# A change to a kernel

A Trainium2 kernel in raw Bass. Each change is traced through the code before it is run; then its result is given, and at the end why.

## The inputs

From the reference program:

~~~python
D_MODEL = 1024
BATCH = 1
SEQ = 512
DEPTH = 2
DEC_BATCH = 8
DEC_SEQ = 4
PAST_LEN = 2048
PAGE_SIZE = 128
F32 = jnp.float32
BRANCH_WIDTH = D_MODEL // 2
N_BRANCH = 4
A_HEAD_DIM = 64
A_HEADS = BRANCH_WIDTH // A_HEAD_DIM
A_KV_HEADS = A_HEADS // 2
IDX_HEADS = 8
IDX_DIM = 64
TOPK_MAX = 256
Q_BLOCK = 128
R_HEADS = 4
R_DK = BRANCH_WIDTH // R_HEADS
R_DV = BRANCH_WIDTH // R_HEADS
R_CHUNK = 128
ROPE_BASE = 10000.0
H_HEADS = 4
H_DK = 128
H_DV = BRANCH_WIDTH // H_HEADS
H_CHUNK = 64
MIN_FORGET = 1e-30
M_HEAD_DIM = 64
M_HEADS = BRANCH_WIDTH // M_HEAD_DIM
M_INNER = M_HEADS * M_HEAD_DIM
M_GROUPS = 2
M_STATE = 128
M_CONV = 4
M_CHUNK = 128
M_CONV_DIM = M_INNER + 2 * M_GROUPS * M_STATE
D_FF = -(-8 * D_MODEL // (3 * 256)) * 256
RMS_EPS = 1e-6
GN_EPS = 1e-6
MASK_VALUE = -1e30
SPLIT_POINTS = tuple(sum(SPLIT_SIZES[:i + 1]) for i in range(len(SPLIT_SIZES) - 1))
D_IN = sum(SPLIT_SIZES)
kernel_name = 'hybrid_dsa_retnet_hgrn2_mamba2_step'
~~~

The reference program's inputs, by name, type and shape:

~~~text
x_prompt: float32 [1, 512, 1024]
x_sample: float32 [8, 4, 1024]
cache_k: float32 [2, 160, 128, 4, 64]
cache_v: float32 [2, 160, 128, 4, 64]
cache_kidx: float32 [2, 160, 128, 64]
state_ret: float32 [2, 8, 4, 128, 128]
state_hgrn: float32 [2, 8, 4, 128, 128]
state_ssm: float32 [2, 8, 8, 64, 128]
state_conv: float32 [2, 8, 3, 1024]
page_table: int32 [8, 16]
norm1_g: float32 [2, 1024]
w_in: float32 [2, 1024, 11344]
q_norm_g: float32 [2, 64]
k_norm_g: float32 [2, 64]
lb_param: float32 [2, 512]
hgrn_norm_g: float32 [2, 128]
A_log: float32 [2, 8]
dt_bias: float32 [2, 8]
D_skip: float32 [2, 8]
conv_w: float32 [2, 4, 1024]
conv_b: float32 [2, 1024]
ssm_norm_g: float32 [2, 512]
w_branch: float32 [2, 4, 512, 1024]
w_out: float32 [2, 1024, 1024]
norm2_g: float32 [2, 1024]
w_gu: float32 [2, 1024, 5632]
w_down: float32 [2, 2816, 1024]
~~~

## The kernel

This version passes the check below. Parts that the changes do not touch are left out, as marked.

~~~python
from contextlib import ExitStack
import numpy as np
import concourse.bass as bass
from concourse import mybir
ALU = mybir.AluOpType
ACT = mybir.ActivationFunctionType
F32 = mybir.dt.float32
I32 = mybir.dt.int32
AX = mybir.AxisListType.X
P = 128
DM = 1024
SEQ = 512
DEPTH = 2
NB = 8
TS = 4
NS = NB * TS
# ... lines 17 to 35 left out
for _n, _w in (("ident", 128), ("ones", 128), ("after", 128), ("tri", 128), ("lv_sum", 7 * 128), ("tri_s", 32), ("after_s", 32),
               ("seqhot", 8), ("qmask", 256), ("lv_mask", 6 * 32), ("lns", 1), ("rdec", 4 * 128), ("rq", 4), ("rk", 4), ("rdec_s", 4 * 32), ("rq_s", 4),
               ("rk_s", 4), ("cos", 5 * 64), ("sin", 5 * 64), ("neg", 128), ("neg_s", 32), ("eps", 1),
               ("rep", 2 * 128), ("wsel", 2 * NS), ("hsel", 8), ("sum4", NS), ("block", 1), ("rk_ht", 1)):
# ... lines 40 to 43 left out
def constants():
# ... lines 45 to 59 left out
    put("seqhot", (t[:, None] // TS) == np.arange(NB)[None])
# ... lines 61 to 107 left out
    put("hsel", (r[:, None] // TS) % 8 == np.arange(8)[None])
# ... lines 109 to 115 left out
def trunk(nc, inp, out):
    es = ExitStack()
    with es:
        sems, stage_sems, stage_stack, group = {}, {}, [None], [None]
        group_sems = {}
        def S(name):
            if name in LAYER_SEMS:
                if name not in sems:
                    sems[name] = es.enter_context(nc.semaphore(name))
                return sems[name]
            if group[0] is not None:
                own, lent = group_sems[group[0]], group_sems.get({"d": "a", "f": "b"}.get(group[0]), {})
                if name not in own:
                    own[name] = list(lent.values())[len(own)] if len(own) < len(lent) else es.enter_context(nc.semaphore(name))
                return own[name]
            if name not in stage_sems:
                stage_sems[name] = stage_stack[0].enter_context(nc.semaphore(name))
            return stage_sems[name]
# ... lines 134 to 180 left out
        def bc(ap, axis, n):
            u = ap.unsqueeze(axis)
            shape = list(u.shape)
            shape[axis] = n
            return u.broadcast_to(shape)
# ... lines 186 to 200 left out
        ps = [es.enter_context(nc.psum_tensor(f"ps{i}", [P, 512], F32)) for i in range(8)]
# ... lines 202 to 205 left out
        def K(name):
            return cst[:, C[name][0]:C[name][0] + C[name][1]]
        ident, ones, tri, after = K("ident"), K("ones"), K("tri"), K("after")
        eps = K("eps")
# ... lines 210 to 257 left out
        J = {name: i for i, (name, _, _) in enumerate(jobs)}
# ... lines 259 to 262 left out
        def stream(sp, upto, l):
            for j in range(issued[0], min(upto, len(jobs))):
# ... lines 265 to 278 left out
                elif name[:2] == "wo":
                    src = inp["w_out"][lay].rearrange("o (c p) n -> p (o c) n", p=P)[:, :, at * 512:at * 512 + 512]
                    sp.dma_start(dst, src).then_inc(S(f"weights_in{j % 2}"), 16)
                elif name[:2] == "gu":
# ... lines 283 to 286 left out
                elif name[:2] == "dn":
# ... lines 288 to 291 left out
                elif name == "ikiw":
# ... lines 293 to 367 left out
        def take_act(act, k):
# ... lines 369 to 379 left out
            elif name == "akv" and in_strips(k):
# ... lines 381 to 383 left out
            elif name == "aq":
                ins = act.activation(keep_at["qn"][0:m, at, :], bank[0:m, :], ACT.Copy)
            elif name == "akv":
                act.activation(keep_at["kn"][0:m, at, :], bank[0:m, 0:256], ACT.Copy)
                ins = act.activation(keep_at["vn"][0:m, at, :], bank[0:m, 256:512], ACT.Copy)
            elif name == "iq":
                ins = act.activation(keep_at["iqT"][:, at // P, t], bank[:, 0:HALF], ACT.Copy)
            elif name == "ikiw":
# ... lines 392 to 395 left out
            elif name[:4] == "gate":
# ... lines 397 to 406 left out
            else:
# ... lines 408 to 415 left out
                elif name == "c0":
# ... lines 417 to 479 left out
        def take_to(who, eng, upto):
            for k in range(done[who], upto):
                if who == "act" and table[k][0][:4] == "gate" and table[k][5] == "act":
                    last = [i for i in range(k) if table[i][5] == "dve" and
                            table[i][0][3:] == table[k][0][5:]]
                    if last:
                        eng.wait_ge(S("taken_dve"), taken_by(last[-1])[1])
# ... lines 487 to 493 left out
        class Share:
            def __init__(self, last, weights):
                self.a = {w: starts_at[0] for w in ("pe", "act", "dve")}
                self.a0, self.b = starts_at[0], starts[END[last]]
                self.cum = np.cumsum(weights) / np.sum(weights)
                self.p = {"pe": 0, "act": 0, "dve": 0}
                self.last = last
# ... lines 501 to 505 left out
            def end(self, who, eng):
                assert self.p[who] in (0, len(self.cum)) or who == "dve", (who, self.p[who], len(self.cum))
                finish_to(who, eng, self.last)
        starts_at = [0]
        def prologue():
            ar = Arena(arena, 0, AN)
            xnat = ar.take(5, DM)
            with nc.Block() as block:
# ... lines 514 to 536 left out
                def _(act):
# ... lines 538 to 542 left out
                    act.activation(lbt[:, :], lbt[:, :], ACT.Exp).then_inc(S("lb_exp"), 1)
                @block.vector
                def _(dve):
# ... lines 546 to 549 left out
                    vch.link(dve, dve.tensor_scalar(rows_at[:, :], rows_at[:, :], 32.0, K("block"), ALU.mult, ALU.add))
# ... lines 551 to 585 left out
        def rms_act(act, nth):
# ... lines 587 to 590 left out
            act.activation(rstd, rstd, ACT.Exp, scale=-0.5).then_inc(S(f"rstd_ready{nth}"), 1)
# ... lines 592 to 607 left out
        def stage_a(l):
# ... lines 609 to 655 left out
            with Part("a_turn", "a", 1) as a_turn:
                @a_turn.vector
                def _(dve):
                    for a, nh, ss, g, sem in ((qn, 8, ssq, gq, "q"), (kn, 4, ssk, gk, "k")):
# ... lines 660 to 664 left out
                        vch.link(dve, dve.tensor_tensor(a2, a2, bc(ss, 2, 64), ALU.mult))
                        dve.tensor_tensor(a2, a2, bc(g, 1, 5 * nh), ALU.mult).then_inc(S(sem + "_normed"), 1)
# ... lines 667 to 671 left out
                def _(act):
                    for i, ss in enumerate((ssq, ssk)):
                        act.wait_ge(S("qk_sq"), i + 1)
                        ach.link(act, act.activation(ss, ss, ACT.Ln, bias=eps, scale=1.0 / 64))
                        act.activation(ss, ss, ACT.Exp, scale=-0.5).then_inc(S("qk_rstd"), 1)
# ... lines 677 to 689 left out
                def _(pe):
# ... lines 691 to 694 left out
                    for g in range(10):
# ... lines 696 to 705 left out
                        for i, (t0, m) in enumerate(tiles):
                            if g < 4:
                                src = qn[0:m, i, g * P:g * P + P]
                            elif g < 8:
# ... lines 710 to 740 left out
            with Part("a_attend", "a", 2) as a_attend:
# ... lines 742 to 745 left out
                def _(pe):
                    share.point("pe", pe)
                    a_attend.enter("pe", pe)
                    for i in range(NT):
                        L = (i + 1) * P
                        q0 = i * P
                        for hp in range(4):
                            if hp >= 2:
                                pe.wait_ge(S("idx_relu"), 8 * i + 2 * hp - 2)
                            elif i:
# ... lines 756 to 798 left out
                def _(act):
                    share.point("act", act)
                    for i in range(NT):
# ... lines 802 to 811 left out
                        def probs(h):
# ... lines 813 to 816 left out
                            act.activation(Pr[:, n % 2, 0:L], St[:, n % 2, 0:L], ACT.Exp, bias=mx[:, n % 2, 0:1],
# ... lines 818 to 838 left out
                def _(dve):
                    for i in range(NT):
# ... lines 841 to 850 left out
                        vch.link(dve, dve.tensor_tensor(score[:, L - P:L], score[:, L - P:L], K("neg"), ALU.add))
                        topk(dve, score[:, 0:L], work[:, 0:L], bias[:, 0:L], m8, TOPK_P if L > TOPK_P else L)
                        vch.link(dve, dve.tensor_tensor(bias[:, L - P:L], bias[:, L - P:L], K("neg"), ALU.add))
# ... lines 854 to 879 left out
        def stage_a_sample(l, idx_at, keep, vn, kTs, iwn, qT, ikT, iqT):
# ... lines 881 to 914 left out
            with Part("a_sample", "a", 3, ("pe", "pool")) as a_sample:
# ... lines 916 to 919 left out
                def _(pool):
# ... lines 921 to 938 left out
                    for q in range(1, 64):
                        if 6 <= q < 38:
                            pool.wait_ge(S("k_turned"), 2 * (q - 6) + 2)
                        elif q >= 38:
# ... lines 943 to 950 left out
                def _(pe):
                    share.point("pe", pe)
                    a_sample.enter("pe", pe)
                    for g in range(2):
                        mm = pe.matmul(ps[4][:, g * 8:g * 8 + 8], K("rep")[0:NS, g * P:g * P + P], iwn[0:NS, 4, :])
# ... lines 956 to 1027 left out
                    for u in range(10):
# ... lines 1029 to 1032 left out
                        pe.matmul(ps[4 + u % 2][:, 0:w], K("rep")[0:NS, g * P:g * P + P], score[0:NS, c * 512:c * 512 + w]).then_inc(S("bias_spread"), 1)
# ... lines 1034 to 1064 left out
                    for b in range(NB):
                        for j in range(2):
                            mm = pe.matmul(ps[0][:, j * 256 + b * 32:j * 256 + b * 32 + 32], Os[:, b, j * P:j * P + P], K("sum4"))
# ... lines 1068 to 1070 left out
                def _(act):
# ... lines 1072 to 1103 left out
                    for g in range(2):
                        act.wait_ge(S("smax_ready"), g + 1)
                        act.activation(St[:, g, :], St[:, g, :], ACT.Exp, bias=mx[:, g:g + 1], accum_out=sm[:, g:g + 1]).then_inc(S("sexp_ready"), 1)
# ... lines 1107 to 1126 left out
                def _(dve):
# ... lines 1128 to 1134 left out
                    for g in range(2):
                        vch.link(dve, dve.tensor_tensor(w8[:, g, :], ps[4][:, g * 8:g * 8 + 8], K("hsel"), ALU.mult))
                        vch.link(dve, dve.tensor_reduce(wcol[:, g:g + 1], w8[:, g, :], AX, ALU.add))
                        ins = dve.tensor_scalar(WS[:, g, :], K("wsel")[:, g * NS:g * NS + NS], wcol[:, g:g + 1], None, ALU.mult)
# ... lines 1139 to 1154 left out
                    vch.link(dve, dve.tensor_tensor(score[0:NS, PAST:LK], score[0:NS, PAST:LK], K("neg_s")[0:NS], ALU.add))
                    topk(dve, score[0:NS], score[0:NS], score[0:NS], m8, TOPK_S)
                    dve.tensor_tensor(score[0:NS, PAST:LK], score[0:NS, PAST:LK], K("neg_s")[0:NS], ALU.add).then_inc(S("bias_ready"), 1)
# ... lines 1158 to 1179 left out
        def stage_retention(l):
# ... lines 1181 to 1199 left out
            with Part("retention", "b", 4) as retention:
                @retention.tensor
                def _(pe):
# ... lines 1203 to 1212 left out
                    for i, (t0, m) in enumerate(tiles):
                        last = i == 4
# ... lines 1215 to 1223 left out
                        if not last:
# ... lines 1225 to 1247 left out
                        if not last:
# ... lines 1249 to 1263 left out
                        if not last:
# ... lines 1265 to 1267 left out
                def _(act):
# ... lines 1269 to 1276 left out
                    for i, (t0, m) in enumerate(tiles):
# ... lines 1278 to 1285 left out
                        act.activation(r, r, ACT.Exp, scale=-0.5).then_inc(S("b_rstd"), 1)
# ... lines 1287 to 1292 left out
                def _(dve):
                    hv = lambda a, m: a[0:m, :].rearrange("p (h d) -> p h d", h=4)
                    L = vch.link
                    def rotate(i):
                        m = tiles[i][1]
                        last = i == 4
                        dve.wait_ge(S(f"b_tile_in{i % 2}"), 16 * (i // 2 + 1))
                        cs = bc(K("cos").rearrange("p (t f) -> p t f", t=5)[0:m, i, :], 1, 4)
                        sn = bc(K("sin").rearrange("p (t f) -> p t f", t=5)[0:m, i, :], 1, 4)
# ... lines 1302 to 1311 left out
                        L(dve, dve.tensor_tensor(hv(qr, m), hv(qr, m), bc(K("rq_s" if last else "rq")[0:m], 2, P), ALU.mult))
                        dve.tensor_tensor(hv(kd[i % 2], m), hv(kr, m), bc(K("rk_s" if last else "rk")[0:m], 2, P), ALU.mult).then_inc(S("b_qk_ready"), 1)
                    share.point("dve", dve)
                    rotate(0)
                    for i, (t0, m) in enumerate(tiles):
                        last = i == 4
                        share.point("dve", dve)
                        dve.wait_ge(S("b_scores"), i + 1)
                        dve.tensor_tensor(A[0:m, 0:4 * m], ps[2][0:m, 0:4 * m], K("rdec_s" if last else "rdec")[0:m], ALU.mult).then_inc(S("b_weights"), 1)
                        share.point("dve", dve)
                        if last:
                            dve.wait_ge(S("b_turn_taken"), i + 1)
                            msk = K("qmask").rearrange("p (b t) -> p b t", b=NB)
                            dve.tensor_tensor(qm.rearrange("p b (h t) -> p b h t", h=4), bc(qT[:, 0:P].rearrange("p (h t) -> p h t", h=4), 1, NB),
                                              bc(msk, 2, 4), ALU.mult).then_inc(S("b_q_masked"), 1)
                            dve.wait_ge(S("b_rows_in"), 16 * 8)
                            dve.tensor_tensor(Vx, bc(v_ht, 1, NB), bc(K("hsel"), 2, P), ALU.mult).then_inc(S("b_v_spread"), 1)
                            dve.wait_ge(S("b_k_turned"), 1)
                            dve.tensor_scalar(kds, ps[4][:, 0:P], K("rk_ht"), None, ALU.mult).then_inc(S("b_kd"), 1)
# ... lines 1331 to 1344 left out
                        nh = 1 if last else 4
# ... lines 1346 to 1351 left out
                        L(dve, dve.tensor_tensor(y, o, bc(mean, 2, P), ALU.subtract))
# ... lines 1353 to 1356 left out
                        L(dve, dve.tensor_tensor(y, y, bc(sq, 2, P), ALU.mult))
                        dve.tensor_tensor(t2[:, 0:nh * P], t2[:, 0:nh * P], g_ht if last else g(i), ALU.mult).then_inc(S("b_y"), 1)
                        share.point("dve", dve)
                        if last:
# ... lines 1361 to 1399 left out
        def stage_hgrn(l):
# ... lines 1401 to 1422 left out
            dec = Es[:, 384:416].rearrange("p (h b) -> p b h", h=4)
# ... lines 1424 to 1432 left out
            lvz = K("lv_sum").rearrange("p (l t) -> p l t", l=7)
            mask = K("lv_mask").rearrange("p (s n) -> p s n", s=6)
            share = Share("wb11", [5] + [3, 3, 4, 4, 4, 3] * 4 + [3, 3, 4, 4, 4])
            with Part("hgrn", "c", 5) as hgrn:
                @hgrn.gpsimd
                def _(pool):
                    pool.memset(A, 0.0).then_inc(S("c_A_zero"), 1)
                    for i in range(4):
# ... lines 1441 to 1443 left out
                        pool.tensor_tensor(g4, g4, bc(ghg, 1, 4), ALU.mult).then_inc(S("c_gain"), 1)
# ... lines 1445 to 1449 left out
                    for half in range(2):
                        for h in range(4):
                            s0 = S0[:, half * 4:half * 4 + 4, h, :]
                            pool.tensor_tensor(s0, s0, bc(dec[:, half * 4:half * 4 + 4, h], 2, P), ALU.mult).then_inc(S("c_state_decayed"), 1)
                @hgrn.tensor
                def _(pe):
# ... lines 1456 to 1509 left out
                    def start_rows():
# ... lines 1511 to 1514 left out
                        for h in range(4):
                            mm = pe.matmul(ps[5][h * NS:h * NS + NS, 0:P], K("after_s")[0:NS], sf(4)[0:NS, h * P:h * P + P])
                        mm.then_inc(S("c_aft"), 1)
                        for h in range(4):
                            w = sf(4)[0:NS, h * P:h * P + P]
                            pe.matmul(ps[0][:, h * 96:h * 96 + 32], w, K("tri_s")[0:NS])
                            pe.matmul(ps[0][:, h * 96 + 32:h * 96 + 96].rearrange("p (s t) -> p s t", s=2), w, lvz[0:NS, 0:2, 0:NS])
                            mm = pe.matmul(ps[0][:, 384 + h * NB:384 + h * NB + NB], w, K("seqhot")[0:NS])
# ... lines 1523 to 1587 left out
                def _(act):
# ... lines 1589 to 1593 left out
                    def take_start(i):
# ... lines 1595 to 1601 left out
                        act.activation(kd[i % 2], ps[5][:, :], ACT.Exp).then_inc(S("c_kexp"), 1)
                    def decays(i, h):
# ... lines 1604 to 1607 left out
                        for half in range(2):
                            act.wait_ge(S("c_z"), 2 * (4 * i + h) + half + 1)
                            act.activation(E[hp][:, h % 2, 4 * half:4 * half + 4].rearrange("p s t -> p (s t)"), ps[(0, 5)[half]][:, :], ACT.Exp).then_inc(S("c_e"), 1)
# ... lines 1611 to 1619 left out
                    for i in range(4):
# ... lines 1621 to 1631 left out
                        else:
# ... lines 1633 to 1636 left out
                            act.activation(kds, ps[5][:, 0:P], ACT.Exp).then_inc(S("c_kexp"), 1)
                            act.wait_ge(S("c_z"), 33)
                            act.wait_ge(S("c_x"), 8)
                            act.activation(Es, ps[0][:, 0:416], ACT.Exp).then_inc(S("c_es"), 1)
# ... lines 1641 to 1649 left out
                        act.activation(sm[:, 1, :], sm[:, 1, :], ACT.Exp, scale=-0.5, bias=K("lns")).then_inc(S("c_rstd"), 1)
# ... lines 1651 to 1663 left out
                    act.activation(sm[:, 1, 0:1], sm[:, 1, 0:1], ACT.Exp, scale=-0.5, bias=K("lns")).then_inc(S("c_rstd"), 1)
# ... lines 1665 to 1671 left out
                def _(dve):
# ... lines 1673 to 1720 left out
                    for i in range(4):
# ... lines 1722 to 1731 left out
                        dve.tensor_tensor(Dm[:, 0:4], ps[1][:, :].rearrange("p (s h n) -> p s h n", s=4, h=4), bc(mask[:, 0:4], 2, 4), ALU.mult)
                        L(dve, dve.tensor_tensor(Dm[:, 4:6], ps[2][:, 0:256].rearrange("p (s h n) -> p s h n", s=2, h=4), bc(mask[:, 4:6], 2, 4), ALU.mult))
# ... lines 1734 to 1784 left out
                    msk = K("qmask").rearrange("p (b t) -> p b t", b=NB)
                    dve.tensor_tensor(qm.rearrange("p b (h t) -> p b h t", h=4), bc(QDs, 1, NB), bc(msk, 2, 4), ALU.mult).then_inc(S("c_q_masked"), 1)
# ... lines 1787 to 1789 left out
                    L(dve, dve.tensor_tensor(Dm[0:NS, 0:3], ps[1][0:NS, 0:384].rearrange("p (s h n) -> p s h n", s=3, h=4), bc(mask[0:NS, 0:3], 2, 4), ALU.mult))
                    dve.wait_ge(S("c_out"), 4)
                    dve.tensor_reduce(As[0:NS], Dm[0:NS, 0:3].rearrange("p s h n -> p h n s"), AX, ALU.add).then_inc(S("c_A"), 1)
                    dve.tensor_tensor(Vx, bc(v_ht, 1, NB), bc(K("hsel"), 2, P), ALU.mult).then_inc(S("c_v_spread"), 1)
# ... lines 1794 to 1808 left out
                def _(sp):
                    last = J["wb11"]
                    for i in range(1, 4):
# ... lines 1812 to 1819 left out
                        if i >= 2:
                            stream(sp, last + i - 2, l)
# ... lines 1822 to 1827 left out
                    stream(sp, last + 1, l)
                    sp.wait_ge(S("c_sp"), 4)
                    sp.dma_start(out["hgrn_prompt"][lay].rearrange("o b h d e -> d (o b h) e"), Sp).then_inc(S("hgrn_stored"), 16)
                    stream(sp, last + 3, l)
        def stage_ssm(l):
# ... lines 1833 to 1849 left out
            with Part("conv", "d", 6) as conv:
# ... lines 1851 to 1854 left out
                def _(dve):
# ... lines 1856 to 1861 left out
                    L(dve, dve.tensor_tensor(ut, dt, bc(dtb, 1, 5), ALU.add))
# ... lines 1863 to 1866 left out
                    dve.scalar_tensor_tensor(a, dt, -1.0, bc(ea, 1, 5), ALU.mult, ALU.mult).then_inc(S("a_ready"), 1)
# ... lines 1868 to 1882 left out
                def _(act):
# ... lines 1884 to 1890 left out
                    act.activation(ea, alog, ACT.Exp)
                    ach.link(act, act.activation(au, au, ACT.Exp, scale=-1.0))
# ... lines 1893 to 1898 left out
                        act.activation(xc[:, c, SEQ:T], accs[:, c % 2, :], ACT.Silu).then_inc(S("conv_taken"), 1)
                        share_c.point("act", act)
                    share_c.end("act", act)
                    act.wait_ge(S("conv_state_turned"), 1)
                    for half in range(2):
                        act.activation(cp[0:3, half * 512:half * 512 + 512], ps[half][0:3, :], ACT.Copy)
                        ins = act.activation(cs[0:24, half * 512:half * 512 + 512], ps[2 + half][0:24, :], ACT.Copy)
                    ins.then_inc(S("conv_state_ready"), 1)
                @conv.tensor
                def _(pe):
                    share_c.point("pe", pe)
                    conv.enter("pe", pe)
                    pe.wait_ge(S("conv_in"), 16)
                    for c in range(8):
                        mm = pe.transpose(ps[4][:, c * 24:c * 24 + 24], cst_in[0:24, c * P:c * P + P], ident[0:24, 0:24])
                    mm.then_inc(S("conv_in_turned"), 1)
                    for c in range(8):
                        share_c.point("pe", pe)
                    share_c.end("pe", pe)
                    pe.wait_ge(S("conv_in_taken"), 1)
                    pe.wait_ge(S("a_ready"), 1)
                    for i in range(4):
                        for n, w in enumerate((tri, after, ones)):
                            pe.matmul(ps[4][:, 256 + i * 24 + n * 8:256 + i * 24 + n * 8 + 8], w, a[:, i, :])
                    for n, w in enumerate((K("tri_s"), K("after_s"))):
                        pe.matmul(ps[4][0:NS, 352 + n * 8:352 + n * 8 + 8], w[0:NS], a[0:NS, 4, :])
                    pe.wait_ge(S("tail_ready"), 1)
                    pe.wait_ge(S("d_in"), 16 * 3)
                    for c in range(8):
                        at = c % 4 * P
                        pe.transpose(ps[c // 4][0:3, at:at + P], raw[:, c, SEQ:SEQ + 3], ident)
                        mm = pe.transpose(ps[2 + c // 4][0:24, at:at + P], tail[:, c, :], ident)
                    mm.then_inc(S("conv_state_turned"), 1)
                @conv.sync
                def _(sp):
                    for w in range(4):
                        sp.wait_ge(S(f"spilled{w}"), spilled_by("xbc1", w))
                    sp.dma_start(xT[:, 0:4, :], saved_x[:, 0:4, :]).then_inc(S("x_left_back"), 16)
                    sp.dma_start(cst_in[0:24, :], inp["state_conv"][lay].rearrange("o b j n -> (o b j) n")).then_inc(S("conv_in"), 16)
                    sp.dma_start(xs_in, spill_x[:, SEQ:T].rearrange("(c p) t -> p c t", p=P)).then_inc(S("d_in"), 16)
                    sp.wait_ge(S("d_padded"), 1)
                    for half in range(2):
                        sp.dma_start(raw[:, half * 4:half * 4 + 4, 3:SEQ + 3],
                                     spill_x[half * 512:half * 512 + 512, 0:SEQ].rearrange("(c p) t -> p c t", p=P)).then_inc(S("d_in"), 16)
                    S0 = arena[:, 2 * 4 * 512:2 * 4 * 512 + NB * 4 * P].rearrange("p (b h e) -> p (b h) e", b=NB, h=4)
                    sp.dma_start(out["hgrn_sample"][lay].rearrange("o b h d e -> d (o b h) e"), S0).then_inc(S("hgrn_stored"), 16)
                    stream(sp, J["wb21"] + 1, l)
                    sp.wait_ge(S("conv_state_ready"), 1)
                    sp.dma_start(out["conv_prompt"][lay].rearrange("o b j n -> (o b j) n"), cp[0:3, :]).then_inc(S("conv_stored"), 16)
                    sp.dma_start(out["conv_sample"][lay].rearrange("o b j n -> (o b j) n"), cs[0:24, :]).then_inc(S("conv_stored"), 16)
            ar = Arena(arena, keep, ANB)
            z = ar.take(2, 512)
            h0 = Arena(brT_, 0, 8 * T).take(NB, 4, P)
            AW, W = ar.take(8 * P), ar.take(8 * P)
            xn2, xw, hp, y = ar.take(2, 512), ar.take(512), ar.take(512), ar.take(512)
            t_x = AW[:, 512:1024]
            Bn2 = ar.take(2, 256)
            ecs = ar.take(5, 3, 8)
            wt = ar.take(8)
            ss = ar.take(2)
            dec = ar.take(4, NB)
            t = xw
            hs = (W[:, 0:512], AW[:, 0:512])
            CM = W[:, 512:1024].rearrange("p (g b t) -> p g b t", g=2, b=NB)
            Bx = AW.rearrange("p (b s) -> p b s", b=NB)
            qt = xn2[:, 1, 0:258]
            xw_qt = xn2[:, 1, 384:512]
            added = (0, 1, 4, 3)
            def load_state(sp):
                for b in range(0, NB, 2):
                    sp.dma_start(h0[:, b:b + 2].rearrange("p b q s -> p (b q) s"),
                                 inp["state_ssm"][lay, b:b + 2].rearrange("o b (q x) p s -> (x p) (o b q) s", x=2)).then_inc(S("ssm_in"), 16)
            share = Share("gate31", [5, 2] + [2, 2, 2, 2, 1] * 5)
            job0 = J["gate31"] - 1
            with Part("scan", "d", 7) as scan:
                @scan.gpsimd
# ... lines 1975 to 1982 stand in the diff
                @scan.sync
                def _(sp):
                    for i, (t0, m) in enumerate(tiles):
                        if i >= 2:
                            sp.wait_ge(S("d_y"), i - 1)
                        sp.dma_start(z[0:m, i % 2, :], spill[8, t0:t0 + m, :]).then_inc(S(f"z_in{i % 2}"), 16)
                        if i == 1:
                            load_state(sp)
                        if i >= 2:
                            stream(sp, min(job0 + i - 1, job0 + 2), l)
                    stream(sp, job0 + 4, l)
                    sp.wait_ge(S("ssm_new"), 8)
                    sp.dma_start(out["ssm_sample"][lay].rearrange("o b (q x) p s -> (x p) (o b q) s", x=2), h0.rearrange("p b q s -> p (b q) s")).then_inc(S("ssm_stored"), 16)
                    sp.wait_ge(S("ssm_prompt_ready"), 1)
                    sp.dma_start(out["ssm_prompt"][lay].rearrange("o b (q x) p s -> (x p) (o b q) s", x=2), hp.rearrange("p (q s) -> p q s", q=4)).then_inc(S("ssm_stored"), 16)
                    stream(sp, J["wo0"] + 1, l)
                    sp.wait_ge(S("taken_dve"), taken_by(END["wb31"] - 1)[1])
                    sp.dma_start(xT[:, 4:8, :], saved_x[:, 4:8, :]).then_inc(S("x_back"), 16)
                    stream(sp, J["wo1"] + 1, l)
                    sp.wait_ge(S("ssm_stored"), 32)
                @scan.tensor
                def _(pe):
                    def front(i):
                        t0, m = tiles[i]
                        for c in range(4):
                            pe.transpose(ps[0][0:m, c * P:c * P + P], xc[:, c, t0:t0 + m], ident)
                        for c in range(2):
                            pe.transpose(ps[1][0:m, c * P:c * P + P], xc[:, 4 + c, t0:t0 + m], ident)
                        for c in range(2):
                            mm = pe.matmul(ps[1][0:m, 256 + c * m:256 + c * m + m], xc[:, 4 + c, t0:t0 + m], xc[:, 6 + c, t0:t0 + m])
                        mm.then_inc(S("d_turned"), 1)
                    share.point("pe", pe)
                    scan.enter("pe", pe)
                    front(0)
                    share.point("pe", pe)
                    for i, (t0, m) in enumerate(tiles):
                        Bn = Bn2[:, i % 2]
                        last = i == 4
                        triu, aft = (K("tri_s")[0:NS], K("after_s")[0:NS]) if last else (tri, after)
                        if last:
                            pe.wait_ge(S("ssm_prompt_ready"), 1)
                        if i == 0:
                            pe.wait_ge(S("d_decays"), 1)
                        pe.wait_ge(S("d_segs"), i + 1)
                        for h in range(8):
                            mm = pe.matmul(ps[3 + h // 4][0:m, h % 4 * m:h % 4 * m + m], AW[0:m, h * m:h * m + m], triu)
                        mm.then_inc(S("d_seg_sums"), 1)
                        share.point("pe", pe)
                        share.point("pe", pe)
                        pe.wait_ge(S("d_weights"), i + 1)
                        if i >= 1:
                            pe.wait_ge(S("d_y_taken"), i)
                        for h in range(8):
                            mm = pe.matmul(ps[5][0:m, h * 64:h * 64 + 64], W[0:m, h * m:h * m + m], t_x[0:m, h * 64:h * 64 + 64])
                        if not last:
                            for gg in range(2):
                                if i > 0:
                                    pe.matmul(ps[3][0:m, gg * 256:gg * 256 + 256], xc[:, 6 + gg, t0:t0 + m], hp[:, gg * 256:gg * 256 + 256])
                                mm = pe.matmul(ps[4][:, gg * 256:gg * 256 + 256], Bn[0:m, gg * P:gg * P + P], xw[0:m, gg * 256:gg * 256 + 256])
                            mm.then_inc(S("d_out"), 1)
                            front(i + 1)
                        else:
                            mm.then_inc(S("d_out"), 1)
                            for q in range(4):
                                r = slice(q * NS, q * NS + NS)
# ... lines 2048 to 2053 stand in the diff
                                if b >= 2:
                                    pe.wait_ge(S("hs_taken"), b - 1)
                                for qq in range(4):
                                    mm = pe.transpose(ps[1 + b % 2 * 3][:, qq * P:qq * P + P], h0[:, b, qq, :], ident)
                                mm.then_inc(S("hs_turned"), 1)
                            turn_state(0)
                            pe.wait_ge(S("c_masked"), 1)
                            for b in range(NB):
                                if b < NB - 1:
                                    turn_state(b + 1)
                                pe.wait_ge(S("hs_taken"), b + 1)
                                for gg in range(2):
# ... lines 2066 to 2075 stand in the diff
                        for c in range(4):
                            mm = pe.transpose(ps[5][:, c * m:c * m + m], y[0:m, c * P:c * P + P], ident[0:m, 0:m])
                        mm.then_inc(S("d_y_turned"), 1)
                        if last:
                            pe.wait_ge(S("b_spread"), 1)
                            pe.wait_ge(S("ssm_decays"), 1)
                            for half in range(2):
                                for q in range(4):
                                    if half:
                                        pe.wait_ge(S("ssm_new"), q + 1)
                                    r = slice(q * NS, q * NS + NS)
                                    pe.matmul(ps[added[q]][:, :], xw_qt[r], Bx[r, half * 4:half * 4 + 4, :].rearrange("p b s -> p (b s)")).then_inc(S("ssm_add"), 1)
                                if half == 0:
                                    share.point("pe", pe)
                        else:
                            share.point("pe", pe)
                        if i == 3:
                            for qq in range(4):
                                mm = pe.transpose(ps[4][:, qq * P:qq * P + P], hp[:, qq * P:qq * P + P], ident)
                            mm.then_inc(S("hp_turned"), 1)
                    share.end("pe", pe)
                    pe.wait_ge(S("d_y_taken"), 5)
                    finish_to("pe", pe, "wb31")
                @scan.scalar
                def _(act):
                    def take_front(i):
                        m = tiles[i][1]
                        act.wait_ge(S("d_turned"), i + 1)
                        act.activation(xn2[0:m, i % 2, :], ps[0][0:m, :], ACT.Copy)
                        act.activation(Bn2[0:m, i % 2, :], ps[1][0:m, 0:256], ACT.Copy).then_inc(S("d_taken"), 1)
                    act.preload_act_table_set(LN_EXP)
                    act.activation(ecs[:, 0:4].rearrange("p i k h -> p (i k h)"), ps[4][:, 256:352], ACT.Exp)
                    act.activation(ecs[0:NS, 4, 0:2].rearrange("p k h -> p (k h)"), ps[4][0:NS, 352:368], ACT.Exp).then_inc(S("d_decays"), 1)
                    share.point("act", act)
                    take_front(0)
                    share.point("act", act)
                    for i, (t0, m) in enumerate(tiles):
                        last = i == 4
                        act.wait_ge(S("d_seg_sums"), i + 1)
                        for half in range(2):
                            ins = act.activation(W[0:m, half * 4 * m:half * 4 * m + 4 * m], ps[3 + half][0:m, 0:4 * m], ACT.Exp)
                        ins.then_inc(S("d_seg_exp"), 1)
                        share.point("act", act)
                        share.point("act", act)
                        if last:
# ... lines 2121 to 2133 stand in the diff
                        act.wait_ge(S("d_sq"), i + 1)
                        ach.link(act, act.activation(ss[0:m, :], ss[0:m, :], ACT.Ln, bias=eps[0:m], scale=1.0 / 256))
                        act.activation(ss[0:m, :], ss[0:m, :], ACT.Exp, scale=-0.5).then_inc(S("d_rstd"), 1)
                        share.point("act", act)
                        act.wait_ge(S("d_y_turned"), i + 1)
                        if i == 0:
                            act.wait_ge(S("conv_stored"), 32)
                        act.activation(brT[:, 12:16, t0:t0 + m], ps[5][:, 0:4 * m].rearrange("p (c t) -> p c t", c=4), ACT.Copy).then_inc(S("d_y_taken"), 1)
                        share.point("act", act)
                        if i == 3:
                            act.wait_ge(S("hp_turned"), 1)
                            act.activation(hp[:, :], ps[4][:, :], ACT.Copy).then_inc(S("ssm_prompt_ready"), 1)
                    share.end("act", act)
                    finish_to("act", act, "wb31")
                @scan.vector
                def _(dve):
                    L = vch.link
                    def v3(x, m, k):
                        return x[0:m].rearrange("p (k d) -> p k d", k=k)
                    def segments(i):
                        m = tiles[i][1]
                        aft = K("after_s")[0:NS] if i == 4 else after
                        dve.tensor_tensor(AW[0:m, 0:8 * m].rearrange("p (h n) -> p h n", h=8), bc(aft, 1, 8), bc(a[0:m, i, :], 2, m), ALU.mult).then_inc(S("d_segs"), 1)
                    share.point("dve", dve)
                    segments(0)
                    share.point("dve", dve)
                    for i, (t0, m) in enumerate(tiles):
                        last = i == 4
                        triu = K("tri_s")[0:NS] if last else tri
                        xn, Bn, ec = xn2[:, i % 2], Bn2[:, i % 2], ecs[:, i]
                        dve.wait_ge(S("d_taken"), i + 1)
                        cbm = ps[1][0:m, 256:256 + 2 * m].rearrange("p (g n) -> p g n", g=2)
                        L(dve, dve.tensor_tensor(v3(y, m, 1)[:, 0, 0:2 * m].rearrange("p (g n) -> p g n", g=2), cbm, bc(triu, 1, 2), ALU.mult))
                        L(dve, dve.tensor_tensor(wt[0:m, :], ec[0:m, 1, :], dt[0:m, i, :], ALU.mult))
                        L(dve, dve.tensor_tensor(v3(xw, m, 8), v3(xn, m, 8), bc(wt[0:m, :], 2, 64), ALU.mult))
                        dve.wait_ge(S("d_seg_exp"), i + 1)
                        L(dve, dve.tensor_tensor(v3(t_x, m, 8), v3(xn, m, 8), bc(dt[0:m, i, :], 2, 64), ALU.mult))
                        dve.tensor_tensor(W[0:m, 0:8 * m].rearrange("p (g h n) -> p g h n", g=2, h=4), W[0:m, 0:8 * m].rearrange("p (g h n) -> p g h n", g=2, h=4),
# ... lines 2172 to 2211 stand in the diff
                                for q in range(4):
                                    n = 4 * half + q
                                    dve.wait_ge(S("ssm_add"), n + 1)
                                    dve.wait_ge(S("ssm_decayed"), n + 1)
                                    st = h0[:, half * 4:half * 4 + 4, q, :]
                                    dve.tensor_tensor(st, st, ps[added[q]][:, :].rearrange("p (b s) -> p b s", b=4), ALU.add).then_inc(S("ssm_new"), 1)
                                if half == 0:
                                    share.point("dve", dve)
                        else:
                            share.point("dve", dve)
                    share.end("dve", dve)
                    finish_to("dve", dve, "wb31")
        def stage_ff(l):
            ff = Arena(arena, 0, AN - 4 * T).take(FC, T)
            ff_end = FC * T
            rest = Arena(arena, ff_end, AN - 4 * T)
            br = Arena(brT_, T, 16 * T)
            t_gu = br.take(3, 4, HALF)
            s_wo = Arena(brT_, T, 16 * T).take(2, 3, 4, P)
            t_wo = Arena(brT_, 7 * T, 16 * T).take(3, 4, HALF)
            t_dn = [br.take(3, 6, HALF), Arena(hT_, 0, KC * T).take(3, 5, HALF)]
            s_gu = [Arena(arena, ff_end, AN - 4 * T).take(3, 4, P), Arena(stage, 0, 4 * 512).take(3, 4, P)]
            s_first = Arena(brT_, 13 * T, 16 * T).take(3, 4, P)
            s_dn = [rest.take(3, 6, P), Arena(brT_, T, 16 * T).take(3, 6, P)]
            part_of = [[sg[:, u + 2 * b, h * HALF:h * HALF + HALF] for u in range(2) for h in range(2)] for b in range(2)]
            lo, hi = slice(0, HALF), slice(HALF, T)
            gu, dn, n_all = 4, 26, 34
            seven = (1, 6, 2, 7, 5, 3, 4)
            event = {1: 0, 6: 1, 2: 2, 7: 3, 5: 4, 3: 5, 4: 6}
            order, free, bank_of, freed_by = {}, [(0, 0)] * 8, {}, {}
            behind_sums, sums_banks = {}, set()
            def place(n, p):
                order[n, p] = len(order) + 1
                early = n < gu or (n < gu + 2 and p < 3)
                b = min(range(2 if early else 0, 8), key=lambda i: free[i])
                bank_of[n, p], freed_by[n, p] = b, free[b]
                behind_sums[n, p] = b < 2 and b not in sums_banks
                if b < 2:
                    sums_banks.add(b)
                free[b] = (6 * n + event[p], n + 1 if p == 1 else 0)
            for first, count in ((0, 4), (gu, 22), (dn, 4), (dn + 4, 4)):
                u = 0
                if first == gu:
                    free[0] = free[1] = (6 * gu - 1, 0)
                if first <= dn:
                    for n, p in [(0, 1), (1, 1), (0, 2), (1, 2)] + [(n, p) for n in range(2) for p in (6, 7, 5, 3, 4)]:
                        place(first + n, p)
                    u = 2
                for n in range(first + u, first + count):
                    for p in seven:
                        place(n, p)
            ff_order[0] = order
            def bank(n, p):
                return ps[bank_of[n, p]][:, lo]
            def kn(n):
                return 4 if n < dn else 6 if n < dn + 4 else 5
            def job_of(n):
                return J[f"wo{n // 2}" if n < gu else f"gu{(n - gu) // 2}" if n < dn else f"dn{n - dn}"]
            def weights(n):
                k = kn(n)
                if n < dn:
                    w = slot3(job_of(n))
                    a, b = (n % 2 * 256, n % 2 * 256 + P) if n < gu else (n % 2 * P, 256 + n % 2 * P)
                else:
                    w = slot[job_of(n) % 2].rearrange("p (c n) -> p c n", n=256)
                    a, b = 0, P
                return w[:, 0:k, a:a + P], w[:, k:2 * k, a:a + P], w[:, 0:k, b:b + P], w[:, k:2 * k, b:b + P]
            def sums(n):
                if n == gu:
                    return s_first
                if n < dn:
                    return s_wo[:, n % 2] if n < gu else s_gu[n % 2]
                return s_dn[n % 2][:, :, 0:kn(n), :]
            def right(n):
                k = kn(n)
                src, c, t = (mg, 0, t_wo) if n < gu else (hT, 0, t_gu) if n < dn else (ff, 0, t_dn[0]) if n < dn + 4 else (ff, 12, t_dn[1])
                return (src[:, c:c + k, lo], src[:, c:c + k, hi], src[:, c + k:c + 2 * k, lo], src[:, c + k:c + 2 * k, hi],
# ... lines 2289 to 2291 left out
            with Part("ff", "f", 8) as ff_part:
# ... lines 2293 to 2296 left out
                def _(pe):
                    ff_part.enter("pe", pe)
                    for n, p in order:
# ... lines 2300 to 2327 left out
                        elif taken:
# ... lines 2329 to 2333 left out
                def _(act):
                    def copy_p1(n):
                        if gu + 2 <= n < dn + 2:
                            act.wait_ge(S("pair_done"), n - 1 - gu)
                        elif n >= 2:
# ... lines 2339 to 2356 left out
                    for n in range(gu, n_all):
# ... lines 2358 to 2360 left out
                        elif n not in (gu, gu + 1, dn + 1):
# ... lines 2362 to 2388 left out
                def _(dve):
# ... lines 2390 to 2403 left out
                    def right_sums(n, step):
# ... lines 2405 to 2410 left out
                        elif step == 1:
                            vch.link(dve, dve.tensor_tensor(t2, r22, t1, ALU.subtract))
                        elif step == 2:
# ... lines 2414 to 2614 left out
~~~

## The check

Each version is built for the chip and then run in the instruction-level simulator with its race detector on. The run must end, and the outputs must be finite and agree with the reference within bounds. A version can fail by a data race, a semaphore race, a deadlock, NaN or inf, wrong values, a read of memory that it has not written, or a refusal by the build. The simulator fills memory that was never written with NaN and refuses most reads of bytes that still belong to an earlier tile.

## Change 1, to the kernel above

~~~diff
--- before.py
+++ after.py
@@ -1975,8 +1975,8 @@
                 def _(pool):
                     pool.wait_ge(S("ssm_in"), 64)
                     pool.wait_ge(S("ssm_decays"), 1)
-                    pool.wait_ge(S("hs_turned"), 8)
                     for half in range(2):
+                        pool.wait_ge(S("hs_turned"), 4 * half + 4)
                         for q in range(4):
                             st = h0[:, half * 4:half * 4 + 4, q, :]
                             pool.tensor_tensor(st, st, bc(dec[:, q, half * 4:half * 4 + 4], 2, P), ALU.mult).then_inc(S("ssm_decayed"), 1)
@@ -2048,6 +2048,9 @@
                                 pe.matmul(ps[0][r, 0:P], xc[:, q, SEQ:T], ident)
                                 pe.matmul(ps[0][r, P:2 * P], xc[:, 4 + q // 2, SEQ:T], ident)
                                 mm = pe.matmul(ps[0][r, 2 * P:2 * P + 2], ident[0:NS, 0:NS], wt[0:NS, 2 * q:2 * q + 2])
+                            pe.wait_ge(S("a_spread"), 1)
+                            for qq in range(4):
+                                mm = pe.matmul(ps[0][:, 384 + qq * NB:384 + qq * NB + NB], y[0:NS, qq * P:qq * P + P], K("seqhot")[0:NS])
                             mm.then_inc(S("d_rows"), 1)
                             pe.wait_ge(S("ssm_in"), 64)
                             def turn_state(b):
@@ -2066,10 +2069,6 @@
                                     mm = pe.matmul(ps[3][0:NS, gg * 256:gg * 256 + 256], CM[:, gg, b, :], hs[b % 2][:, gg * 256:gg * 256 + 256],
                                                    start=(b == 0 and gg == 0), stop=(b == NB - 1 and gg == 1), skip_group_check=True)
                                 mm.then_inc(S("hs_used"), 1)
-                            pe.wait_ge(S("a_spread"), 1)
-                            for qq in range(4):
-                                mm = pe.matmul(ps[1][:, qq * NB:qq * NB + NB], y[0:NS, qq * P:qq * P + P], K("seqhot")[0:NS])
-                            mm.then_inc(S("ssm_decay_sums"), 1)
                         share.point("pe", pe)
                         share.point("pe", pe)
                         pe.wait_ge(S("d_y"), i + 1)
@@ -2121,13 +2120,12 @@
                             act.wait_ge(S("d_out"), 5)
                             act.wait_ge(S("d_rows"), 1)
                             act.activation(qt, ps[0][:, 0:258], ACT.Copy).then_inc(S("d_rows_taken"), 1)
+                            act.activation(dec.rearrange("p q b -> p (q b)"), ps[0][:, 384:416], ACT.Exp).then_inc(S("ssm_decays"), 1)
                             for b in range(NB):
                                 act.wait_ge(S("hs_turned"), b + 1)
                                 if b >= 2:
                                     act.wait_ge(S("hs_used"), b - 1)
                                 act.activation(hs[b % 2][:, :], ps[1 + b % 2 * 3][:, :], ACT.Copy).then_inc(S("hs_taken"), 1)
-                            act.wait_ge(S("ssm_decay_sums"), 1)
-                            act.activation(dec.rearrange("p q b -> p (q b)"), ps[1][:, 0:32], ACT.Exp).then_inc(S("ssm_decays"), 1)
                         else:
                             take_front(i + 1)
                         share.point("act", act)
@@ -2172,40 +2170,42 @@
                                           bc(y[0:m, 0:2 * m].rearrange("p (g n) -> p g n", g=2), 2, 4), ALU.mult).then_inc(S("d_weights"), 1)
                         share.point("dve", dve)
                         share.point("dve", dve)
-                        dve.wait_ge(S("d_out"), i + 1)
                         if last:
                             msk = K("qmask").rearrange("p (b t) -> p b t", b=NB)
+                            dve.wait_ge(S("d_out"), 5)
                             dve.tensor_copy(v3(y, NS, 8), bc(a[0:NS, 4, :], 2, 64)).then_inc(S("a_spread"), 1)
                             for gg in range(2):
                                 ins = dve.tensor_tensor(CM[:, gg], bc(xc[:, 6 + gg, SEQ:T], 1, NB), msk, ALU.mult)
                             ins.then_inc(S("c_masked"), 1)
                             dve.wait_ge(S("d_rows_taken"), 1)
                             dve.tensor_tensor(xw_qt.rearrange("p (x d) -> p x d", x=2), qt[:, 0:P].rearrange("p (x d) -> p x d", x=2), bc(qt[:, 2 * P:2 * P + 2], 2, 64), ALU.mult)
-                            dve.wait_ge(S("ssm_decays"), 1)
-                            dve.wait_ge(S("hs_used"), 8)
-                            dve.tensor_tensor(Bx, bc(qt[:, P:2 * P], 1, NB), bc(K("hsel"), 2, P), ALU.mult).then_inc(S("b_spread"), 1)
                         else:
-                            if i == 0:
-                                L(dve, dve.tensor_copy(hp[:, :], ps[4][:, :]))
-                            else:
-                                L(dve, dve.tensor_tensor(v3(hp, P, 8), v3(hp, P, 8), bc(ec[:, 2, :], 2, 64), ALU.mult))
-                                L(dve, dve.tensor_tensor(hp[:, :], hp[:, :], ps[4][:, :], ALU.add))
+                            dve.wait_ge(S("d_out"), i + 1)
                         dve.wait_ge(S(f"z_in{i % 2}"), 16 * (i // 2 + 1))
                         L(dve, dve.tensor_tensor(v3(t, m, 8), v3(xn, m, 8), bc(dskip[0:m, :], 2, 64), ALU.mult))
                         L(dve, dve.tensor_tensor(t[0:m, :], t[0:m, :], ps[5][0:m, :], ALU.add))
+                        if last:
+                            dve.wait_ge(S("hs_used"), 8)
                         if i > 0:
                             L(dve, dve.tensor_tensor(v3(y, m, 8), ps[3][0:m, :].rearrange("p (k d) -> p k d", k=8), bc(ec[0:m, 0, :], 2, 64), ALU.mult))
                             L(dve, dve.tensor_tensor(t[0:m, :], t[0:m, :], y[0:m, :], ALU.add))
                         L(dve, dve.tensor_tensor(y[0:m, :], t[0:m, :], z[0:m, i % 2, :], ALU.mult))
                         L(dve, dve.tensor_tensor(t[0:m, :], y[0:m, :], y[0:m, :], ALU.mult))
                         dve.tensor_reduce(ss[0:m, :], v3(t, m, 2), AX, ALU.add).then_inc(S("d_sq"), 1)
-                        if not last:
-                            segments(i + 1)
+                        if last:
+                            dve.tensor_tensor(Bx, bc(qt[:, P:2 * P], 1, NB), bc(K("hsel"), 2, P), ALU.mult).then_inc(S("b_spread"), 1)
+                        elif i == 0:
+                            L(dve, dve.tensor_copy(hp[:, :], ps[4][:, :]))
+                        else:
+                            L(dve, dve.tensor_tensor(v3(hp, P, 8), v3(hp, P, 8), bc(ec[:, 2, :], 2, 64), ALU.mult))
+                            L(dve, dve.tensor_tensor(hp[:, :], hp[:, :], ps[4][:, :], ALU.add))
                         share.point("dve", dve)
                         share.point("dve", dve)
                         dve.wait_ge(S("d_rstd"), i + 1)
                         L(dve, dve.tensor_tensor(v3(y, m, 2), v3(y, m, 2), bc(ss[0:m, :], 2, 256), ALU.mult))
                         dve.tensor_tensor(y[0:m, :], y[0:m, :], gssm[0:m, :], ALU.mult).then_inc(S("d_y"), 1)
+                        if not last:
+                            segments(i + 1)
                         dve.wait_ge(S("d_y_turned"), i + 1)
                         if last:
                             for half in range(2):
~~~

### Trace

**Step 1. Hunks in order.**
- Pool: one wait of `hs_turned` at 8 becomes a wait at `4 * half + 4` inside the half loop. Buffers h0 and dec.
- PE, `d_rows` group: gains a wait on `a_spread` and four matmuls of y by `seqhot` into ps[0] columns 384:416. `d_rows` now rides on the last of these.
- PE, after the hs loop: the same four matmuls into ps[1] and the increment of `ssm_decay_sums` go.
- ACT: the Exp into dec moves before the hs copies and reads ps[0][:, 384:416]. The wait on `ssm_decay_sums` goes.
- DVE: the `d_out` wait is split over the branches. Waits on `ssm_decays` and an early `hs_used` go. `hs_used` is waited just before ps[3] is read. Bx and the hp update move after `d_sq`, and `segments(i + 1)` moves after `d_y`.

**Step 2. Can Pool decay a state that PE still has to transpose?**
`turn_state(b)` increments `hs_turned` on its fourth transpose, so value 4 means b = 0..3 are read, because matmuls complete in program order. Half 0 writes `h0[:, 0:4, q, :]`, while PE may still read b = 4..7, which are other bytes. Half 1 waits for 8. Each half's bytes are read before they are scaled.

**Step 3. The new region of ps[0].**
At i = 4 the rows matmuls fill columns 0:128, 128:256 and 256:258, one quadrant per q. The new ones fill 384+8*qq, so 384:416, on all 128 partitions. lhsT is y[0:32, 128 columns] and rhs is [32, 8], so the output [128, 8] fits one bank. Starting matmuls clear written-bits in bank 0 but not data, as the Trainium skill's PSUM page says, and none of these groups accumulates across instructions.
Who last read ps[0]? `take_front(4)` did, on ACT. PE is past `d_weights` 5, which DVE gives after waiting `d_taken` 5. The write is ordered after that read.

**Step 4. Who reads ps[0] after, and who overwrites it?**
ACT waits `d_rows` 1, copies 0:258, then takes Exp of 384:416. PE's turns go to ps[1] and ps[4], and CM products to ps[3], so ACT meets nobody in bank 0. The next writer is `ps[added[0]]`, behind `pe.wait_ge(S("b_spread"), 1)` and `pe.wait_ge(S("ssm_decays"), 1)`. The latter is incremented by the Exp itself, which closes the overlap.

**Step 5. Is there a cycle through a_spread?**
PE increments `d_out` to 5 before the rows group. DVE waits `d_out` 5, then writes y and gives `a_spread`. PE then gives `d_rows`, ACT gives `d_rows_taken`, and DVE waits that only after `c_masked` has been issued. No edge leads back. ACT's hs copies follow the Exp, and PE's `turn_state(0)` does not need them. Share points keep their counts and places among the phases; their bodies are left out.

**Step 6. y at the last tile.**
The a_spread copy overwrites y. PE's transposes of tile 3's y are done, since DVE waited `d_y_turned` 4. The masked scores in y were consumed by the `d_weights` multiply, which precedes `d_out` 5.
The next writer is `v3(y, m, 8), ps[3]...`, after `d_rows_taken` and `hs_used` 8. Both follow the seqhot matmuls on PE. The dropped `ssm_decays` wait therefore leaves y covered.

**Step 7. DVE work now ahead of hs_used.**
`t = xn * dskip` reads xn2[:, 0], while qt and xw_qt sit in xn2[:, 1]. t is xw, which PE does not read at tile 4. ps[5] is complete at `d_out` 5 and is rewritten only after `d_y` 5. ps[3] is read after `hs_used` 8, when all sixteen CM products are in, and q = 3 of `added` overwrites it only after `d_y`. These reads stand.

**Step 8. Bx moved late.**
Bx is all of AW. Its lower half is hs[1], last read by the matmul of b = 7, so `hs_used` 8 covers it; its upper half is t_x, covered by `d_out` 5. It reads qt, still intact. PE needs it through `b_spread`, waited after `d_y` 5, and DVE issues Bx before `d_y`. The unlinked xw_qt multiply is separated from `b_spread` by many linked operations.

**Step 9. hp moved after d_sq, tiles 0 to 3.**
Tile 0: `hp` copies ps[4] after `d_out` 1. PE next writes ps[4] in tile 1's segment sums, behind `d_segs` 2. `segments(1)` now follows `d_y`, hence the linked copy. Tile 1 reads hp in `ps[3]` products after `d_weights` 2, later still.
Tile 2 in the middle: scaling hp waits `d_out` 3, so PE's read of the old hp is done. Tile 3: PE transposes hp into ps[4] after `d_y` 4, and both hp operations are linked before it. ACT's write back into hp follows `hp_turned`. Intermediate `front(i + 1)` touches only ps[0] and ps[1].

**Step 10. segments moved after d_y.**
AW is overwritten after `d_out` i+1, so t_x has been read. Does PE stall before giving what DVE needs? After `d_y` PE transposes y, gives `d_y_turned`, runs a point, then waits `d_segs` i+2. DVE issues segments before waiting `d_y_turned`, so it cannot be held behind PE. At i = 3 PE waits `ssm_prompt_ready`, which hangs on ACT and `hp_turned` only.

**Step 11. hs buffers, the removed semaphore and dec.**
ACT's first hs copies write W and AW after `d_out` 5, with segment inputs and W read. CM in W[:, 512:1024] waits the same count. `ssm_decay_sums` loses both its increment and its wait. In group "d" lent semaphores are taken by position, so later names may shift by one; the clearing lies in left-out lines, and the printed allocator accepts a shorter list. dec is written once before Pool's `ssm_decays` wait; Exp is in the preloaded set's use already.

**Step 12. Weighing.**
No fault was found in values, order or space; operands are legal for their engines. The riskiest new access is the decay sum in ps[0][:, 384:416], later overwritten by state additions; PE's kept wait on `ssm_decays` closes it. Residual doubt lies in the unseen share points and semaphore lending. The forecast is that the version passes.

Verdict before the run: it passes the check (chance of passing: 88 in 100).

### Result

The version passed the check. It also gave the right result on a Trainium2 chip.

## Why change 1 passed

A near version failed with a data race:

~~~text
PsumBankConflict: PSUM bank conflict (core 0): Activation READ(ps0) and the earlier PE WRITE(ps0) both use PSUM bank 0, partitions 0-31, and nothing orders them: the earlier instruction is PE instruction #3644 and engine Activation is only synchronized with PE instructions through #3636.
Prior Instruction I-4640 :  PE Matmult out=[dt.float32@ps0_set+408:[[512, 128], [1, 8]]] in=[dt.float32@cst_set+1472:[[3748, 32], [1, 8]], dt.float32@arena_set+9896:[[17840, 32], [1, 128]]] start_tensor_calc=True stop_tensor_calc=True tile_size=(32, 128) tile_position=(0, 0)  update:S[kidx_in21]++1
[cut]
~~~

From that version to this one (the hunks that bear on the fault; 3 others are left out):

~~~diff
--- before.py
+++ after.py
@@ -2049,4 +2049,7 @@
                                 pe.matmul(ps[0][r, P:2 * P], xc[:, 4 + q // 2, SEQ:T], ident)
                                 mm = pe.matmul(ps[0][r, 2 * P:2 * P + 2], ident[0:NS, 0:NS], wt[0:NS, 2 * q:2 * q + 2])
+                            pe.wait_ge(S("a_spread"), 1)
+                            for qq in range(4):
+                                mm = pe.matmul(ps[0][:, 384 + qq * NB:384 + qq * NB + NB], y[0:NS, qq * P:qq * P + P], K("seqhot")[0:NS])
                             mm.then_inc(S("d_rows"), 1)
                             pe.wait_ge(S("ssm_in"), 64)
@@ -2058,8 +2061,4 @@
                                 mm.then_inc(S("hs_turned"), 1)
                             turn_state(0)
-                            pe.wait_ge(S("a_spread"), 1)
-                            for qq in range(4):
-                                mm = pe.matmul(ps[0][:, 384 + qq * NB:384 + qq * NB + NB], y[0:NS, qq * P:qq * P + P], K("seqhot")[0:NS])
-                            mm.then_inc(S("ssm_decay_sums"), 1)
                             pe.wait_ge(S("c_masked"), 1)
                             for b in range(NB):
~~~

The place most likely to break is bank 0 at the last tile. ACT copies `ps[0][:, 0:258]` into qt, while PE writes the decay sums into `ps[0][:, 384:416]`. The columns are disjoint, but the Trainium skill's PSUM page states the deciding rule: two engines on one bank and quadrant collide at any address.

Here the four `seqhot` matmuls stand before `mm.then_inc(S("d_rows"), 1)`. ACT's `act.wait_ge(S("d_rows"), 1)` therefore covers them, since matmuls complete in program order. Afterwards, in the printed lines, PE leaves bank 0 alone until `pe.wait_ge(S("ssm_decays"), 1)`, which the Exp increments after both ACT reads.

The near version gave `d_rows` after the row matmuls only, then ran `turn_state(0)` and the sums. Its message names PE #3644 writing `ps0_set+408`, which is 384 + 3*8, the last sum. ACT was synchronized only through #3636. Four transposes and four sums make the eight instructions #3637 to #3644, so #3636 is likely the `d_rows` matmul and the ACT read likely the qt copy. The near version's ACT lines are not printed; its wait on `ssm_decay_sums` likely stood after that copy and protected only the Exp. This version passed the check and gave the right result on the chip.

The trace in hindsight. Step 4 decided it: ACT "waits `d_rows` 1" before both reads, and PE's work in between goes to ps[1], ps[4] and ps[3]. Step 1 had recorded that `d_rows` "now rides on the last of these".

One step is false. Step 10 says "At i = 3 PE waits `ssm_prompt_ready`"; the wait is under `if last`, so at i = 4. Its conclusion stands.

Step 12 named the later overwrite as the riskiest point; the near run shows that the order of an ACT read of bank 0, likely the qt copy, against the sums was the one that breaks.

Steps 5 and 11 left share points and lent semaphores to unseen lines, and step 8 leaned on the unprinted link helper. The pass settles those doubts for this version. The message's `S[kidx_in21]` on the matmul likely shows such lending.

To carry over. When matmuls are added to a PSUM bank that another engine reads at other columns, check that they precede the increment which that reader waits on, or wait for the read to end.
